# A change to a kernel

A Trainium2 kernel in raw Bass. Each change is traced through the code before it is run; then its result is given, and at the end why.

## The inputs

From the reference program:

~~~python
D_MODEL = 1024
BATCH = 1
SEQ = 512
DEPTH = 1
HEAD_DIM = 128
MIX_WIDTH = D_MODEL
GDN_WIDTH = MIX_WIDTH // 2
RET_WIDTH = MIX_WIDTH - GDN_WIDTH
GDN_HEADS = GDN_WIDTH // HEAD_DIM
RET_HEADS = RET_WIDTH // HEAD_DIM
SHORT_CONV = 4
FFN_CONV = 3
D_FF = ((8 * D_MODEL // 3 + 255) // 256) * 256
CHUNK = 64
RET_ROPE_BASE = 10000.0
EPS = 1e-6
IN_SPLITS = (GDN_WIDTH, GDN_WIDTH, GDN_WIDTH, GDN_WIDTH, GDN_HEADS, GDN_HEADS,
             RET_WIDTH, RET_WIDTH, RET_WIDTH, RET_WIDTH)
IN_COLS = 4 * GDN_WIDTH + 2 * GDN_HEADS + 4 * RET_WIDTH
DEPTH_2 = 2
N_ATTN_HEADS = 8
HEAD_DIM_2 = D_MODEL // 16
ATTN_DIM = N_ATTN_HEADS * HEAD_DIM_2
Q_BLOCK = 128
FORGET_BIAS_MEAN = 3.0
POOL_WINDOWS = (2, 4, 8, 16)
N_POOL_GROUPS = len(POOL_WINDOWS)
POOL_GROUP_DIM = D_MODEL // 8
POOL_DIM = N_POOL_GROUPS * POOL_GROUP_DIM
EVEN_IN_DIM = 3 * ATTN_DIM + N_ATTN_HEADS + POOL_DIM
EVEN_MIX_DIM = ATTN_DIM + POOL_DIM
CONV_DIM = D_MODEL
CONV_WIDTH = 31
D_FF_2 = 2816
def setup_inputs(seed=0):
    out = dict(first_inputs(seed))
    for name, value in second_inputs(seed + 1).items():
        if name != "x":
            out[name + "_2"] = value
    return out
def setup_inputs(seed=0):
    import zlib
    import numpy as np
    out = dict(_drawn_inputs(seed))
    spreads = {}
    factors = {'gdn_norm_w': 5.494,
     'mlp_norm_w': 3.598,
     'even_q_norm_g_2': 5.637,
     'even_k_norm_g_2': 4.501,
     'odd_dw_b_2': 3.266,
     'odd_ln_b_2': 6.625,
     'ffn_conv_b_2': 3.185}
    for name, (base, spread) in spreads.items():
        noise = np.random.default_rng([zlib.crc32(name.encode()), seed]).standard_normal(out[name].shape)
        drawn = base * np.exp(spread * noise) if base else spread * noise
        out[name] = __import__('jax').numpy.asarray(drawn.astype(out[name].dtype))
    for name, factor in factors.items():
        out[name] = (out[name] * factor).astype(out[name].dtype)
    return out
~~~

## The kernel

This version passes the check below. Parts that the changes do not touch are left out, as marked.

~~~python
from collections import namedtuple
from contextlib import ExitStack
import numpy as np
import concourse.bass as bass
from concourse import mybir
F32 = mybir.dt.float32
F32R = mybir.dt.float32r
ALU = mybir.AluOpType
ACT = mybir.ActivationFunctionType
AX = mybir.AxisListType.X
P = 128
S = 512
# ... lines 13 to 18 left out
AH, AD = 8, 64
TAPS_GDN, TAPS_FF, TAPS_DW = 4, 3, 31
# ... lines 21 to 28 left out
RING = 4
NEG = -3.0e38
# ... lines 31 to 33 left out
COLS = dict(attn_norm=DK, mlp_norm=DK, final_norm=DK, even_norm=DK, odd_norm=DK, ffn_norm0=DK, ffn_norm1=DK,
            ln_g=DK, ln_b=DK, dw_b=DK, pool_scale=len(WINDOWS), gdn_norm=1, q_norm=1, k_norm=1,
            a_log=1, ab_bias=1, b_f=1, gdn_conv=12 * TAPS_GDN, mlp_conv=2 * FC * TAPS_FF,
# ... lines 37 to 67 left out
    def give(self, sem):
        self.made[sem] = self.made.get(sem, 0) + 1
        self.newest = sem
        return sem
# ... lines 72 to 76 left out
        self.met[sem] = self.met.get(sem, 0) + k
        return self.met[sem]
def names(**members):
    return namedtuple("Names", members)(**members)
GROUPS = 33 + 2 * DK + (2 * FC + DK) + 17 + 2 * DK + (2 * FC + DK) + 3 * DK + (2 * FC + DK)
ROOT_COUNT = {0: 1, 1: 2, 3: 5, 4: 6, 5: 7}
SMALL = 2 * P
COMMON = 3 * DK * S + RAWS * BLK + 2 * RING * BLK + NCOLS + SMALL + 4 * S + DK + TB + 1
ARENA = 212800 // 4 - COMMON - 24
SEMS = """cols_ready cols_rest consts_ready mix_ready mask_ready decay_ready even_ready out_stored
 hi_ready lo_ready block_done evac eps_ready vec_step act_step
 nh_ready sq_ready nl_ready acc_done stat_done root_done rcol_done rcol_ready wfe_ready
 sqb_ready accb_done second_sum both_roots
# ... lines 90 to 96 stand in the diff
 f_for_act f_logged f_rows att_squared att_summed att_logged att_root att_scaled
 mixed_ready pooled pool_hi pool_low forget_done forget_row forget_read scores_done scored powers weights_ready turned turned_ready
 att_done att_hi att_low
 sigmoid_done conf_glu taps_done taps_used pivot_done pivot_ready
 u_chunks u_square u_squared ln_sums ln_done delta_square delta_ready variance rstd_ready ln_scaled ln_silu ln_hi ln_low""".split()
def allocate(nc, ctx):
    def sb(name, shape, dt=F32):
        return ctx.enter_context(nc.sbuf_tensor(name, shape, dt))
    consts = sb("consts", [P, SMALL])
    return names(
        res=sb("res", [P, DK, S]), nh=sb("nh", [P, DK, S], F32R), nl=sb("nl", [P, DK, S], F32R),
        raw=sb("raw", [P, RAWS, BLK]), wh=sb("wh", [P, RING, BLK], F32R), wl=sb("wl", [P, RING, BLK], F32R),
        cols=sb("cols", [P, NCOLS]), consts=consts, ones=consts[:, 0:P], ident=consts[:, P:2 * P],
        acc=sb("acc", [P, S]), r=sb("r", [P, S]), sq=sb("sq", [P, 2, S]), wfe=sb("wfe", [P, DK]), rcol=sb("rcol", [P, TB]),
        eps=sb("eps", [P, 1]),
        bank=[ctx.enter_context(nc.psum_tensor(f"bank{i}", [P, S], F32)) for i in range(8)],
        raw_ready=[ctx.enter_context(nc.semaphore(f"raw_ready{i}")) for i in range(RAWS)],
        packed=[ctx.enter_context(nc.semaphore(f"packed{i}")) for i in range(KEPT)],
        shifted=[ctx.enter_context(nc.semaphore(f"shifted{i}")) for i in range(KEPT)],
        x_ready=[ctx.enter_context(nc.semaphore(f"x_ready{i}")) for i in range(DK)],
        **{s: ctx.enter_context(nc.semaphore(s)) for s in SEMS})
# ... lines 118 to 124 left out
def tensor_program(c, m1, ff, m2, cf, e):
    n = Counts()
    bank = c.bank
    held = {}
    at = dict(piece=0, group=0)
    def mm(out, lhsT, rhs, start, stop):
        return e.matmul(out, lhsT, rhs, start=start, stop=stop, skip_group_check=True)
    def split_product(out, wh, wl, xh, xl, start, stop):
        mm(out, wh, xh, start, False)
        mm(out, wh, xl, False, False)
        return mm(out, wl, xh, False, stop)
# ... lines 136 to 144 left out
    def piece(j, xh, xl, ks, first=True, last=True, ready=None, base=0):
# ... lines 146 to 148 left out
        for i, k in enumerate(ks):
            if ready is not None:
                e.wait_ge(ready, base + k + 1)
            done = split_product(bank[j][:, :], c.wh[:, g % RING, i * P:(i + 1) * P], c.wl[:, g % RING, i * P:(i + 1) * P],
                                 xh[:, k, :], xl[:, k, :], first and i == 0, last and i == len(ks) - 1)
        done.then_inc(n.give(c.block_done), 1)
    def first_pair():
        at["piece"] += 2
        for j, k in [(0, 0), (0, 1), (1, 0), (1, 1)] + [(j, k) for k in range(2, DK) for j in range(2)]:
# ... lines 158 to 161 left out
            done = split_product(bank[j][:, :], c.wh[:, j, k * P:(k + 1) * P], c.wl[:, j, k * P:(k + 1) * P],
                                 c.nh[:, k, :], c.nl[:, k, :], k == 0, k == DK - 1)
            if k == DK - 1:
                done.then_inc(n.give(c.block_done), 1)
    def token_pieces(ready=None, base=0, between=None, fn=None):
        for w in range(RING):
# ... lines 168 to 172 left out
            for t in range(TB):
                if w == 0:
                    take(t)
                for k in (2 * w, 2 * w + 1):
                    ts, ws = slice(t * P, (t + 1) * P), slice((k % 2) * S, (k % 2 + 1) * S)
                    done = split_product(bank[t][:, :], c.nh[:, k, ts], c.nl[:, k, ts],
                                         c.wh[:, g % RING, ws], c.wl[:, g % RING, ws], k == 0, k == DK - 1)
            done.then_inc(n.give(c.block_done), 1)
            for i in (between or {}).get(w, ()):
                fn(i)
    def token_sums(i, j=7):
        vacate(j)
        e.wait_ge(c.acc_done, (DK - 1) * (i + 1))
        mm(bank[j][:, :], c.ones[:, :], c.acc[:, :], True, True).then_inc(n.give(c.stat_done), 1)
    def root_columns(j):
        for t in range(TB):
            done = mm(bank[j][:, t:t + 1], c.r[0:8, t * P:(t + 1) * P], c.ident[0:8, 0:1], True, True)
        done.then_inc(n.give(c.rcol_done), 1)
    def feed_forward(i):
# ... lines 192 to 198 left out
        for m in range(DK):
# ... lines 200 to 202 left out
            for p, (_, w) in enumerate(DOWN):
                piece(j, ff.yh, ff.yl, range(k0, k0 + w), first=p == 0, last=p == len(DOWN) - 1,
# ... lines 205 to 224 left out
    token_pieces()
    steps = [(h, j) for h in range(HEADS) for j in range(TB)]
    def ret_scores(s):
        h, j = steps[s]
        if s >= 2:
            e.wait_ge(c.ret_weighed, s - 1)
        mm(bank[2 + s % 2][:, 0:S - j * P], m1.rk[:, h, j * P:(j + 1) * P], m1.rq[:, h, j * P:S],
           True, True).then_inc(n.give(c.ret_scored), 1)
    def ret_output(s):
        h, j = steps[s]
        e.wait_ge(c.ret_weighed, s + 1)
        if j == 0 and h >= 2:
# ... lines 237 to 247 stand in the diff
        piece(j, c.nh, c.nl, range(DK))
        if 1 <= i <= 8:
            ret_output(2 * i - 2)
            ret_output(2 * i - 1)
        if i < 8:
            if i == 0:
                vacate(2)
                vacate(3)
                e.wait_ge(c.rope_done, 2 * HEADS)
            ret_scores(2 * i)
            ret_scores(2 * i + 1)
        if i == 1:
            vacate(6)
            e.wait_ge(c.decay_rows, 1)
            for t in range(TB):
                done = e.transpose(bank[6][:, t * 64:(t + 1) * 64], m1.rows[0:64, t * P:(t + 1) * P], c.ident[0:64, 0:64])
            done.then_inc(n.give(c.gcols_done), 1)
        if i == 2:
            for h in (0, 1):
                if h == 1:
                    e.wait_ge(c.gcols_ready, 1)
                mm(bank[7 - h % 2][:, :], m1.select[0:64, h * P:(h + 1) * P], m1.rows[0:64, :], True, True).then_inc(n.give(c.spread), 1)
        if i == 4:
            for h in (2, 3):
                e.wait_ge(c.spread_used, h - 1)
# ... lines 273 to 287 stand in the diff
            done = fn(h, bank[j][:, hs[h]])
        return done
    def chunk_bank(t, g):
        i = 4 * t + g
        if i >= 6:
            e.wait_ge(c.chunk_used, i - 5)
        return 2 + i % 6
# ... lines 295 to 304 stand in the diff
            four(chunk_bank(t, 2), lambda h, o: mm(o, m1.gk[:, h, cs], m1.gq[:, h, cs], True, True)).then_inc(n.give(c.chunk_ready), 1)
            if t == 0:
                e.wait_ge(c.gdn_silu, 12)
            four(chunk_bank(t, 3), lambda h, o: e.transpose(o, m1.gv[:, h, cs], c.ident[:, :])).then_inc(n.give(c.chunk_ready), 1)
        if i >= 6:
            e.wait_ge(c.chunk_used, 4 * TB)
            for t in ((0, 1) if i == 6 else (2, 3)):
                e.wait_ge(c.first_T, t + 1)
                four(2 + t, lambda h, o: e.transpose(o, m1.T[:, t, hs[h]], c.ident[:, :])).then_inc(n.give(c.flipped), 1)
    down_slices(0, m1.yrh, m1.yrl, c.ret_low, 0)
    jobs = [(lv, t) for lv in range(1, LEVELS) for t in range(TB)]
    half = P // 2
    def turn(i):
# ... lines 318 to 324 left out
        for h in range(HEADS):
            done = mm(bank[6 + i % 2][:, h * half:(h + 1) * half], m1.M[:, t, hs[h]], odd_blocks(m1.U[:, t, hs[h]], lv), True, True)
        done.then_inc(n.give(c.z_done), 1)
    def grow(i):
# ... lines 329 to 336 left out
        for h in range(HEADS):
            done = mm(bank[2 + i % 2][:, h * half:(h + 1) * half], m1.T[:, t, hs[h]], m1.Z[i % 3][:, h * half:(h + 1) * half], True, True)
        done.then_inc(n.give(c.grown), 1)
# ... lines 340 to 353 left out
    for t in range(1, TB):
        four(1 + t, lambda h, o: mm(o, m1.kbg[:, t, hs[h]], m1.U[:, t, hs[h]], True, True)).then_inc(n.give(c.nw_done), 1)
    def chunk_sum(t):
# ... lines 357 to 359 left out
        mm(bank[7][:, :], c.ones[:, :], m1.osq, True, True).then_inc(n.give(c.o_summed), 1)
    e.wait_ge(c.nw_ready, TB - 1)
    for t in range(TB):
        if t > 0:
            e.wait_ge(c.state_ready, t)
        for h in range(HEADS):
            o = bank[2][:, hs[h]]
            done = mm(o, m1.U[:, t, hs[h]], m1.vb[:, t, hs[h]], True, t == 0)
            if t > 0:
                done = mm(o, m1.nw[t][:, hs[h]], m1.state[t % 2][:, hs[h]], False, True)
        done.then_inc(n.give(c.u_done), 1)
        down_slices(t % 2, m1.yrh, m1.yrl)
        e.wait_ge(c.u_ready, t + 1)
        if t < TB - 1:
            four(3, lambda h, o: mm(o, m1.kd[:, t, hs[h]], m1.u[:, hs[h]], True, True)).then_inc(n.give(c.ds_done), 1)
        if t >= 2:
            e.wait_ge(c.o_used, t - 1)
        for h in range(HEADS):
            o = bank[4 + t % 2][:, hs[h]]
            if t > 0:
                mm(o, m1.state[t % 2][:, hs[h]], m1.qd[:, h, t * P:(t + 1) * P], True, False)
            done = mm(o, m1.u[:, hs[h]], m1.qk[:, t, hs[h]], t == 0, True)
        done.then_inc(n.give(c.o_done), 1)
# ... lines 383 to 393 left out
    def small_product(lhsT, rhs, done, read, j=7):
# ... lines 395 to 399 left out
        mm(bank[j][:, :], lhsT, rhs, True, True).then_inc(n.give(done), 1)
    def att_sum(i, j=7):
        e.wait_ge(c.att_squared, i + 1)
        small_product(m2.half_ones, m2.hsq[i % 2], c.att_summed, (c.att_logged, i + 1), j)
    def forget(h, j=7):
        e.wait_ge(c.f_rows, 1)
        small_product(m2.select[:, h * P:(h + 1) * P], m2.rows[0:AH, :], c.forget_done, (c.forget_read, h + 1), j)
# ... lines 407 to 409 left out
    def second_sum(w):
        if w == 1:
# ... lines 412 to 414 left out
            mm(bank[6][:, :], c.ones[:, :], m2.accb, True, True).then_inc(n.give(c.stat_done), 1)
# ... lines 416 to 434 left out
    def scores(s):
# ... lines 436 to 442 left out
        for q in range(2):
            lo = q * AD
            mm(bank[2 + q][:, 0:(t + 1) * P], m2.q[lo:lo + AD, p, t * P:(t + 1) * P],
               m2.k[lo:lo + AD, p, 0:(t + 1) * P], True, True).then_inc(n.give(c.scores_done), 1)
    def flip(s):
# ... lines 448 to 453 left out
        for q in range(2):
            e.wait_ge(c.weights_ready, 2 * s + q + 1)
            for j in range(t + 1):
                done = e.transpose(bank[4 + q][:, j * P:(j + 1) * P], m2.p[s % 2][q][:, j * P:(j + 1) * P], c.ident[:, :])
            done.then_inc(n.give(c.turned), 1)
    def output(s):
# ... lines 460 to 465 left out
        for j in range(t + 1):
            for q in range(2):
                lo = q * AD
                done = mm(bank[6][lo:lo + AD, t * P:(t + 1) * P], m2.v[:, j, p * P + lo:p * P + lo + AD],
                          m2.pt[s % 2][q][:, j * P:(j + 1) * P], j == 0, j == t)
        done.then_inc(n.give(c.att_done), 1)
# ... lines 472 to 498 left out
    def taps(ch):
# ... lines 500 to 506 left out
        for m in range(PACKED):
            if ch == DK - 1 and m == PACKED - 1:
                e.wait_ge(c.ln_sums, 1)
                mm(bank[6][:, :], c.ones[:, :], cf.sum1, True, False)
                e.wait_ge(c.ln_sums, 2)
                mm(bank[7][:, :], c.ones[:, :], cf.sum2, True, False)
            for j in range(4):
                at_w = (4 * m + j) * 32
                done = mm(bank[4 + q][32 * j:32 * j + 32, :], cf.packed[:, i, at_w:at_w + 32], cf.shifted[:, i, j, 4 * m:4 * m + S],
                          m == 0, m == PACKED - 1)
        done.then_inc(n.give(c.taps_done), 1)
    for ch in range(DK):
# ... lines 519 to 528 left out
        if ch == LAG + 1:
            e.wait_ge(c.taps_used, 1)
            mm(bank[6][:, :], c.ones[:, :], cf.u[:, 0, :], True, True).then_inc(n.give(c.pivot_done), 1)
# ... lines 532 to 535 left out
    mm(bank[6][:, :], c.ones[:, :], cf.u[:, DK - 1, :], False, True).then_inc(n.give(c.ln_done), 1)
    e.wait_ge(c.u_square, DK)
    mm(bank[7][:, :], c.ones[:, :], c.sq[:, (DK - 1) % 2, :], False, True).then_inc(n.give(c.ln_done), 1)
# ... lines 539 to 543 left out
    for k in range(DK):
        for step, (w, x, ready) in enumerate(((c.wh, cf.yh, c.ln_hi), (c.wl, cf.yh, c.ln_hi), (c.wh, cf.yl, c.ln_low))):
            e.wait_ge(ready, k + 1)
            for j in range(3):
                done = mm(bank[j][:, :], w[:, (g + j) % RING, k * P:(k + 1) * P], x[:, k, :],
                          k == 0 and step == 0, k == DK - 1 and step == 2)
                if k == DK - 1 and step == 2:
                    done.then_inc(n.give(c.block_done), 1)
# ... lines 552 to 556 left out
def scalar_program(c, m1, ff, m2, cf, e):
    n = Counts()
    bank = c.bank
    at = dict(feed=0, group=0)
    def act(out, in_, func, sem, **kw):
        return e.activation(out, in_, func, **kw).then_inc(n.give(sem), 1)
    def settle():
        sem, count = n.latest()
        e.wait_ge(sem, count)
# ... lines 566 to 578 left out
    def root(i):
        e.wait_ge(c.stat_done, n.due(c.stat_done))
        act(c.r[:, :], bank[7][:, :], ACT.Ln, c.act_step, bias=c.eps[:, 0:1], scale=1.0 / D)
        settle()
        act(c.r[:, :], c.r[:, :], ACT.Exp, c.root_done, scale=-0.5)
    def chunk_split(i, k):
# ... lines 585 to 587 left out
        act(c.nh[:, k, :], c.res[:, k, :], ACT.Copy, c.nh_ready, scale=col(c, name, k) if i != 2 else c.wfe[:, k:k + 1])
        if k >= 3:
            e.wait_ge(c.acc_done, (DK - 1) * i + k - 2)
        act(c.acc[:, :] if k == 0 else c.sq[:, k % 2, :], c.res[:, k, :], ACT.Square, c.sq_ready)
        if i == 2:
            if k >= 3:
                e.wait_ge(c.accb_done, k - 2)
            act(ff.accb if k == 0 else ff.sqb[k % 2], c.res[:, k, :], ACT.Square, c.sqb_ready, scale=col(c, "final_norm", k))
    def residual(i, pieces):
        if i is not None:
            e.preload_act_table_set(ROOTS)
        for k in range(DK):
            for _ in range(pieces):
                feed()
# ... lines 602 to 613 stand in the diff
        blocks = 2 * FC
        for b in range(blocks + 2):
            if b < blocks:
                feed()
                if b == 0:
                    root(i)
                group()
                if b >= 4:
                    f = (b - 4) // 2
                    if b % 2 == 0:
                        e.wait_ge(c.glu_done, glus + f + 1)
                    else:
                        e.wait_ge(c.al_ready, lows + f + 1)
                kw = dict(bias=col(c, bias, b)) if bias else {}
                act(ff.conv[:, b % 4, :], ff.pad[:, b % 3, TAPS_FF - 1:], ACT.Identity if bias else ACT.Copy, c.tap_done,
                    scale=col(c, conv, b * TAPS_FF + TAPS_FF - 1), **kw)
# ... lines 630 to 642 left out
    for k in range(DK):
# ... lines 644 to 646 left out
        act(c.nh[:, k, :], c.res[:, k, :], ACT.Copy, c.nh_ready, scale=col(c, NORMS[0], k))
# ... lines 648 to 656 left out
    for s in range(2, 9):
        feed()
        if s == 2:
            e.wait_ge(c.cols_rest, 16)
            act(m1.ea[0:HEADS, :], col(c, "a_log", parts=HEADS), ACT.Exp, c.ea_ready)
        if s == 3:
            e.wait_ge(c.rcol_done, 1)
            act(c.rcol[:, :], bank[6][:, 0:TB], ACT.Copy, c.rcol_ready)
    for w in range(RING):
        feed()
    e.wait_ge(c.gates_for_act, 1)
    act(m1.ln[0:64, :], m1.az[0:64, :], ACT.Exp, c.act_step, scale=-1.0)
    settle()
    act(m1.ln[0:64, :], m1.ln[0:64, :], ACT.Ln, c.gates_logged, bias=1.0)
    at["group"] = 13
    def silu(i):
        y = m1.g[i // HEADS][:, i % HEADS, :]
        e.wait_ge(c.gdn_conv, i + 1)
        act(y, y, ACT.Silu, c.gdn_silu)
# ... lines 676 to 685 stand in the diff
        act(m1.g[i // HEADS][:, i % HEADS, :], m1.pad[:, i % 3, TAPS_GDN - 1:TAPS_GDN - 1 + S], ACT.Copy, c.gdn_tap,
            scale=col(c, "gdn_conv", i * TAPS_GDN + TAPS_GDN - 1))
        if i == 2:
            e.wait_ge(c.gcols_done, 1)
            act(m1.gcols[:, :, :].rearrange("p t r -> p (t r)"), bank[6][:, 0:TB * 64], ACT.Copy, c.gcols_ready)
        if i in (3, 5, 7, 9):
            h = (i - 3) // 2
            e.wait_ge(c.ret_done, TB * h + TB)
            act(m1.oret[:, h, :], bank[4 + h % 2][:, :], ACT.Copy, c.ret_copied)
        if i in (4, 6):
            first = 0 if i == 4 else 2
            e.wait_ge(c.dec_ready, 2 if i == 4 else HEADS + 1)
            for t in range(TB):
                for h in (first, first + 1):
                    act(m1.M[:, t, h * P:(h + 1) * P], m1.M[:, t, h * P:(h + 1) * P], ACT.Exp, c.act_step, scale=-1.0,
                        bias=m1.gcols[:, t, 32 + h:33 + h])
            pair = m1.qk[:, :, first * P:(first + 2) * P]
            act(pair, pair, ACT.Exp, c.act_step)
        if i == 6:
            act(m1.kds[:, :, :], m1.kds[:, :, :], ACT.Exp, c.act_step)
            act(m1.kbgs[:, :, :], m1.kbgs[:, :, :], ACT.Exp, c.act_step)
            act(m1.beta[:, :, :], m1.gcols[:, :, 32:32 + HEADS], ACT.Exp, c.decayed)
        if 1 <= i <= 9:
            silu(i - 1)
        if i in (3, 5):
            for h in ((0, 1) if i == 3 else (2, 3)):
                e.wait_ge(c.spread_taken, h + 1)
                act(m1.qd[:, h, :], bank[7 - h % 2][:, :], ACT.Exp, c.spread_used)
        if i == 8:
            square_heads(m1.gk, 0)
        if i == 9:
# ... lines 717 to 729 stand in the diff
    for i in range(9):
        if i < 8:
            if i:
                feed()
            group()
        if i < HEADS:
            act(c.sq[:, i % 2, :], c.sq[:, i % 2, :], ACT.Silu, c.rg_silu)
        elif i < 8:
            act(m1.gg[:, i - HEADS, :], m1.gg[:, i - HEADS, :], ACT.Silu, c.gg_silu)
        if 1 <= i <= HEADS:
            e.wait_ge(c.ret_mix, i)
            act(m1.yrh[:, i - 1, :], c.sq[:, (i - 1) % 2, :], ACT.Copy, c.ret_hi)
# ... lines 742 to 752 left out
    for t in range(1, TB):
        e.wait_ge(c.nw_done, t)
        act(m1.nw[t], bank[1 + t][:, :], ACT.Copy, c.nw_ready, scale=-1.0)
    def o_root(t):
# ... lines 757 to 759 left out
        act(m1.ort, bank[7][:, :], ACT.Ln, c.o_logged, bias=c.eps[:, 0:1], scale=1.0 / P)
        settle()
        act(m1.ort, m1.ort, ACT.Exp, c.o_rooted, scale=-0.5)
# ... lines 763 to 783 left out
    def att_square(i):
        if i >= 2:
            e.wait_ge(c.att_scaled, i - 1)
        act(m2.hsq[i % 2], (m2.q if i % 2 else m2.k)[:, i // 2, :], ACT.Square, c.att_squared)
    def att_root(i, j=7):
        e.wait_ge(c.att_summed, i + 1)
        act(m2.hsq[i % 2], bank[j][:, :], ACT.Ln, c.att_logged, bias=c.eps[:, 0:1], scale=1.0 / AD)
        settle()
        act(m2.hsq[i % 2], m2.hsq[i % 2], ACT.Exp, c.att_root, scale=-0.5)
    def forget(h, j=7):
# ... lines 794 to 796 left out
        act(m2.nrow[:, h % 4, :], bank[j][:, :], ACT.Copy, c.forget_row, scale=-1.0)
    def pool_high(g):
        e.wait_ge(c.pooled, g + 1)
        act(m2.yph[:, g, :], bank[7][:, :], ACT.Copy, c.pool_hi, scale=col(c, "pool_scale", g))
    for w in range(RING):
        feed()
        if w == 1:
            e.wait_ge(c.stat_done, n.due(c.stat_done))
            act(m2.r1, bank[7][:, :], ACT.Ln, c.act_step, bias=c.eps[:, 0:1], scale=1.0 / D)
            settle()
            act(m2.q1, m2.r1, ACT.Exp, c.act_step, scale=-1.0)
            act(m2.r1, m2.r1, ACT.Exp, c.root_done, scale=-0.5)
            e.wait_ge(c.stat_done, n.due(c.stat_done))
            e.wait_ge(c.second_sum, 1)
            act(m2.q1, m2.q1, ACT.Ln, c.act_step, bias=c.eps[:, 0:1], scale=1.0 / D)
            settle()
            act(m2.q1, m2.q1, ACT.Exp, c.root_done, scale=-0.5)
# ... lines 814 to 817 left out
    act(m2.ln[0:AH, :], m2.az[0:AH, :], ACT.Exp, c.act_step, scale=-1.0)
    settle()
    act(m2.ln[0:AH, :], m2.ln[0:AH, :], ACT.Ln, c.f_logged, bias=1.0)
# ... lines 821 to 831 left out
    def softmax(s):
        w = (s % TB + 1) * P
        for q in range(2):
            e.wait_ge(c.scored, 2 * s + q + 1)
            act(m2.p[s % 2][q][:, 0:w], m2.s[q][:, 0:w], ACT.Exp, c.powers, scale=-1.0, bias=m2.nmax[:, q:q + 1],
# ... lines 837 to 871 left out
    for ch in range(DK):
# ... lines 873 to 879 left out
        if ch == LAG + 1:
            e.wait_ge(c.pivot_done, 1)
            act(cf.pivot, bank[6][:, :], ACT.Copy, c.pivot_ready, scale=1.0 / P)
# ... lines 883 to 891 left out
    act(cf.mr, bank[6][:, :], ACT.Square, c.delta_square, scale=1.0 / D)
    act(cf.delta, bank[6][:, :], ACT.Copy, c.delta_ready, scale=1.0 / D)
    e.wait_ge(c.variance, 1)
    act(cf.rstd, cf.rstd, ACT.Ln, c.act_step, bias=c.eps[:, 0:1])
    settle()
    act(cf.rstd, cf.rstd, ACT.Exp, c.rstd_ready, scale=-0.5)
    e.preload_act_table(ACT.Silu)
    for k in range(DK):
        e.wait_ge(c.ln_scaled, k + 1)
        act(cf.t[k % 3], cf.t[k % 3], ACT.Silu, c.ln_silu, bias=col(c, "ln_b", k), scale=col(c, "ln_g", k))
# ... lines 902 to 912 left out
def vector_program(c, m1, ff, m2, cf, e):
    n = Counts()
    bank = c.bank
    at = dict(feed=0, piece=0)
    def tt(out, a, b, op, sem):
        return e.tensor_tensor(out, a, b, op).then_inc(n.give(sem), 1)
# ... lines 919 to 922 left out
    def stt(out, a, s, b, op0, op1, sem):
        return e.scalar_tensor_tensor(out=out, in0=a, scalar=s, in1=b, op0=op0, op1=op1).then_inc(n.give(sem), 1)
    def clear(t, sem=None, value=0.0):
        e.memset(t, value).then_inc(n.give(sem or c.vec_step), 1)
    def settle():
        sem, count = n.latest()
        e.wait_ge(sem, count)
# ... lines 930 to 940 left out
    def chunk_low(i, k):
        e.wait_ge(c.nh_ready, DK * i + k + 1)
        weight = col(c, NORMS[i], k) if i != 2 else c.wfe[:, k:k + 1]
        stt(c.nl[:, k, :], c.res[:, k, :], weight, c.nh[:, k, :].bitcast(F32), ALU.mult, ALU.subtract, c.nl_ready)
# ... lines 945 to 959 left out
    def feed_forward(i, conv, last=False):
# ... lines 961 to 965 left out
        for b in range(blocks + 2):
# ... lines 967 to 975 left out
            if 1 <= b <= blocks:
# ... lines 977 to 979 left out
                stt(y, x[:, 1:1 + S], col(c, conv, p * TAPS_FF + 1), y, ALU.mult, ALU.add, c.vec_step)
                settle()
                stt(y, x[:, 0:S], col(c, conv, p * TAPS_FF), y, ALU.mult, ALU.add, c.conv_done)
# ... lines 983 to 1002 left out
    clear(c.eps[:, :], c.eps_ready, EPS)
    clear(m1.pad[:, 0:3, 0:TAPS_GDN - 1])
    e.wait_ge(c.cols_ready, 16)
    for k in range(DK):
# ... lines 1007 to 1009 left out
        stt(c.nl[:, k, :], c.res[:, k, :], col(c, NORMS[0], k), c.nh[:, k, :].bitcast(F32), ALU.mult, ALU.subtract, c.nl_ready)
# ... lines 1011 to 1050 left out
    for w in range(RING):
# ... lines 1052 to 1057 left out
        if w == 0:
            rope(7)
            settle()
            clear(m1.rows[0:64, :])
# ... lines 1062 to 1069 left out
    def convolve(i):
        x, y = m1.pad[:, i % 3, :], m1.g[i // HEADS][:, i % HEADS, :]
        e.wait_ge(c.gdn_tap, i + 1)
        for tap in (2, 1, 0):
            stt(y, x[:, tap:tap + S], col(c, "gdn_conv", i * TAPS_GDN + tap), y, ALU.mult, ALU.add,
                c.gdn_conv if tap == 0 else c.vec_step)
            if tap:
                settle()
    def chunk_of_heads(tile, h):
        return tile[:, :, h * P:(h + 1) * P]
    def decay_of(h):
        e.wait_ge(c.spread, h + 1)
        src = bank[7 - h % 2].rearrange("p (t s) -> p t s", s=P)
        gc = m1.gcols[:, :, h:h + 1]
        tt(m1.d, src, gc.to_broadcast([P, TB, P]), ALU.subtract, c.vec_step)
        tt(m1.kds[:, :, h:h + 1], src[:, :, P - 1:P], gc, ALU.subtract, c.spread_taken)
        settle()
# ... lines 1087 to 1098 stand in the diff
            e.wait_ge(c.gdn_conv, i - 2)
        scaled(m1.pad[:, i % 3, TAPS_GDN - 1:TAPS_GDN - 1 + S], i % 2 if i else 6)
        feed()
        if i == 0:
            e.wait_ge(c.gates_logged, 1)
            e.wait_ge(c.ea_ready, 1)
            a, b = slice(0, HEADS), slice(32, 32 + HEADS)
            ts(m1.az[a, :], m1.z[a, :], 0.0, ALU.max, c.vec_step)
            ts(m1.az[b, :], m1.z[b, :], 0.0, ALU.min, c.vec_step)
            settle()
            tt(m1.az[a, :], m1.az[a, :], m1.ln[a, :], ALU.add, c.vec_step)
            tt(m1.rows[b, :], m1.az[b, :], m1.ln[b, :], ALU.subtract, c.vec_step)
            settle()
            ts(m1.az[a, :], m1.az[a, :], m1.ea[a, :], ALU.mult, c.vec_step, -1.0, ALU.mult)
            settle()
            for t in range(TB):
                cs = slice(t * P, (t + 1) * P)
                e.tensor_tensor_scan(m1.rows[a, cs], c.ones[a, :], m1.az[a, cs], 0.0, ALU.mult, ALU.add).then_inc(
# ... lines 1117 to 1121 left out
        if i in (3, 5):
            e.wait_ge(c.gcols_ready, 1)
            if i == 3:
                e.wait_ge(c.mask_ready, 16)
                decay_of(0)
                settle()
                decay_of(1)
            else:
                decay_of(2)
                settle()
                decay_of(3)
                tt(m1.kbgs[:, :, :], m1.gcols[:, :, 0:HEADS], m1.gcols[:, :, 32:32 + HEADS], ALU.add, c.dec_ready)
        if i == 7:
            e.wait_ge(c.decayed, 1)
            ts(m1.cd[:, :, :], m1.qd[:, :, :].rearrange("p h (t s) -> p t h s", s=P)[:, :, :, P - 1], 1.0, ALU.mult, c.vec_step)
        if i >= 1:
            convolve(i - 1)
        if i == 11:
# ... lines 1140 to 1145 stand in the diff
    def chunk(t):
        def src(g):
            e.wait_ge(c.chunk_ready, 4 * t + g + 1)
            return bank[2 + (4 * t + g) % 6]
        b = heads_view(src(0)[:, :])
        tt(heads_view(m1.kbg[:, t, :]), b, over_tokens(m1.kbgs[:, t, :]), ALU.mult, c.vec_step)
        tt(heads_view(m1.kd[:, t, :]), b, over_tokens(m1.kds[:, t, :]), ALU.mult, c.chunk_used)
        tt(m1.M[:, t, :], src(1)[:, :], m1.M[:, t, :], ALU.mult, c.chunk_used)
        tt(m1.qk[:, t, :], src(2)[:, :], m1.qk[:, t, :], ALU.mult, c.chunk_used)
        tt(heads_view(m1.vb[:, t, :]), heads_view(src(3)[:, :]), over_tokens(m1.beta[:, t, :]), ALU.mult, c.chunk_used)
    def first_inverse(t):
        tt(heads_view(m1.T[:, t, :]), heads_view(m1.M[:, t, :]), m1.level0.unsqueeze(1).to_broadcast([P, HEADS, P]), ALU.mult, c.vec_step)
        settle()
        tt(heads_view(m1.T[:, t, :]), ident, heads_view(m1.T[:, t, :]), ALU.subtract, c.first_T)
    def ret_low(h):
        e.wait_ge(c.ret_hi, h + 1)
        tt(m1.yrl[:, h, :], c.sq[:, h % 2, :], m1.yrh[:, h, :].bitcast(F32), ALU.subtract, c.ret_low)
    for i in range(9):
        if i < 8:
            arrive()
            if i < HEADS:
                if i >= 2:
                    ret_low(i - 2)
                    settle()
                scaled(c.sq[:, i % 2, :], i % 2)
# ... lines 1171 to 1177 stand in the diff
        if 1 <= i <= TB:
            e.wait_ge(c.rg_silu, i)
            if i == 1:
                e.wait_ge(c.head_scaled, 12)
            tt(c.sq[:, (i - 1) % 2, :], c.sq[:, (i - 1) % 2, :], m1.oret[:, i - 1, :], ALU.mult, c.ret_mix)
            chunk(i - 1)
        if i == TB:
            ret_low(2)
        if i == TB + 1:
            ret_low(3)
            settle()
            e.wait_ge(c.mask_ready, 32)
            first_inverse(0)
            first_inverse(1)
        if i == TB + 2:
            first_inverse(2)
            first_inverse(3)
            for h in range(HEADS):
                tt(m1.qd[:, h, :], m1.qd[:, h, :], m1.gq[:, h, :], ALU.mult, c.vec_step)
# ... lines 1197 to 1218 left out
    def o_mix(t):
# ... lines 1220 to 1222 left out
        stt(m1.o[t % 2], bank[4 + t % 2][:, :], col(c, "gdn_norm"), m1.ort, ALU.mult, ALU.mult, c.o_used)
        settle()
        tt(heads_view(m1.o[t % 2]), heads_view(m1.o[t % 2]), m1.gg[:, :, t * P:(t + 1) * P], ALU.mult, c.o_mix)
    def o_low(t):
        e.wait_ge(c.o_hi, t + 1)
        cs = slice(t * P, (t + 1) * P)
# ... lines 1229 to 1273 left out
    def rest(chunks):
        for k in chunks:
            stt(c.res[:, k, :], c.res[:, k, :], col(c, "final_norm", k), m2.r1, ALU.mult, ALU.mult, c.vec_step)
    def att_scale(i):
        e.wait_ge(c.att_root, i + 1)
        x = (m2.q if i % 2 else m2.k)[:, i // 2, :]
        stt(x, x, m2.qs[:, 0:1] if i % 2 else col(c, "k_norm"), m2.hsq[i % 2], ALU.mult, ALU.mult, c.att_scaled)
    def forget(h, j=7):
        e.wait_ge(c.forget_row, h + 1)
        stt(heads_view(m2.ndiag[:, h % 4, :]), heads_view(bank[j][:, :]), -1.0,
            m2.causal.unsqueeze(1).to_broadcast([P, TB, P]), ALU.mult, ALU.add, c.forget_read)
    def pool(g):
# ... lines 1286 to 1295 left out
        stt(m2.mixed, x[:, 16:], 1.0 / window, u, ALU.mult, ALU.subtract, c.vec_step)
        settle()
        tt(m2.mixed[:, 0:16], x[:, 16:32], m2.count[:, g * 16:(g + 1) * 16], ALU.mult, c.vec_step)
        settle()
        tt(m2.mixed[:, 0:16], m2.mixed[:, 0:16], u[:, 0:16], ALU.subtract, c.mixed_ready)
    def pool_low(g):
        e.wait_ge(c.pool_hi, g + 1)
        stt(m2.ypl[:, g, :], bank[7][:, :], col(c, "pool_scale", g), m2.yph[:, g, :].bitcast(F32),
# ... lines 1304 to 1326 left out
    ts(m2.qs[:, :], col(c, "q_norm"), float(AD) ** -0.5, ALU.mult, c.vec_step)
# ... lines 1328 to 1342 left out
    e.tensor_tensor_scan(m2.rows[0:AH, :], m2.unit[0:AH, :], z, 0.0, ALU.mult, ALU.add).then_inc(n.give(c.f_rows), 1)
# ... lines 1344 to 1356 left out
    def softmax(s):
        p, t = s // TB, s % TB
        lo, hi = t * P, (t + 1) * P
        for q in range(2):
# ... lines 1361 to 1364 left out
            src, out, nmax, part = bank[2 + q], m2.s[q], m2.nmax[:, q:q + 1], m2.part[:, q:q + 1]
            if t:
                settle()
                lowest(out[:, 0:lo], src[:, 0:lo], m2.nrow[:, h % 4, 0:lo], -NEG, part, c.vec_step)
                settle()
            lowest(out[:, lo:hi], src[:, lo:hi], m2.ndiag[:, h % 4, lo:hi], part if t else -NEG, nmax, c.scored)
# ... lines 1371 to 1412 left out
    def last_taps(ch):
        x, y = cf.pad[:, ch % 2, :], cf.y[:, ch % KEPT, :]
        for tap in range(TAPS_DW - 1, 4 * PACKED - 1, -1):
# ... lines 1416 to 1419 left out
            else:
                stt(y, x[:, tap:tap + S], w, y, ALU.mult, ALU.add, c.vec_step)
# ... lines 1422 to 1479 left out
    stt(cf.rstd, bank[7][:, :], 1.0 / D, cf.mr, ALU.mult, ALU.subtract, c.variance)
# ... lines 1481 to 1507 left out
def sync_program(c, m1, m2, cf, d, out, e):
    n = Counts()
    def load(to, src, sem):
        e.dma_start(to, src).then_inc(sem, 16)
# ... lines 1512 to 1540 left out
    for s in range(3, NPIECES):
# ... lines 1542 to 1544 left out
        if s == 6:
            load(m1.masks, d["masks"], c.mask_ready)
            load(m1.decay_all, d["decay"], c.decay_ready)
        if s == 32:
            e.wait_ge(c.head_scaled, 12)
            load(m1.all_levels, d["levels"], c.mask_ready)
# ... lines 1551 to 1564 left out
def build(nc, d, out):
    with ExitStack() as ctx:
# ... lines 1567 to 1573 left out
        def slots(A, first, count=None):
            if count is None:
                return A[:, first * S:(first + 1) * S]
            return A[:, first * S:(first + count) * S].rearrange("p (k s) -> p k s", s=S)
        A = arena(ctx, "mixer1", 0, arena=([P, ARENA], F32))["arena"]
        small, at = {}, SLOTS * S
        for name, shape in dict(gcols=(TB, 64), kds=(TB, HEADS), kbgs=(TB, HEADS), beta=(TB, HEADS), cd=(TB, HEADS)).items():
            w = shape[0] * shape[1]
            small[name] = A[:, at:at + w].rearrange("p (a b) -> p a b", b=shape[1])
            at += w
        small["ea"] = A[:, at:at + 1]
        low = slots(A, 35)
        m1 = names(
            rq=slots(A, 0, 4), rk=slots(A, 4, 4), rv=slots(A, 8, 4), decay=slots(A, 12, 4), pt=slots(A, 16, 3),
# ... lines 1588 to 1599 stand in the diff
            nw=[None, slots(A, 34), slots(A, 22), slots(A, 31)], state=[slots(A, 16), slots(A, 17)], u=slots(A, 7),
            o=[slots(A, 5), slots(A, 6)], ort=slots(A, 4), osq=c.sq[:, 0, :], **small,
            **arena(ctx, "ret_low", 18 * S, yrl=([P, HEADS, S], F32R)), **arena(ctx, "ret_high", 35 * S, yrh=([P, HEADS, S], F32R)),
            **arena(ctx, "gdn_low", 23 * S, ygl=([P, HEADS, S], F32R)), **arena(ctx, "gdn_high", 43 * S, ygh=([P, HEADS, S], F32R)))
        own = arena(ctx, "ff", 0, yh=([P, FC, S], F32R), yl=([P, FC, S], F32R), pad=([P, 3, TAPS_FF - 1 + S], F32),
                    conv=([P, 4, S], F32))
        ff = names(sqb=[own["conv"][:, 0, :], own["conv"][:, 1, :]], accb=own["conv"][:, 2, :], **own)
        B = arena(ctx, "even", 0, arena=([P, ARENA], F32))["arena"]
        small, at = {}, 49 * S
        for name, w in dict(causal=P, sums=P + len(WINDOWS) * 16, qs=1, nmax=2, sum=2, rsum=2, part=2).items():
            small[name] = B[:, at:at + w]
            at += w
        assert at <= 50 * S
        def with_past(first):
            return B[:, first * S:first * S + 2 * (16 + S)].rearrange("p (k s) -> p k s", s=16 + S)
        m2 = names(
            q=slots(B, 0, 4), k=slots(B, 4, 4), v=slots(B, 8, 4), nrow=slots(B, 12, 4), ndiag=slots(B, 16, 4),
            hsq=[slots(B, 20), slots(B, 21)], q1=slots(B, 22), s=[slots(B, 22), slots(B, 23)],
            z=slots(B, 24), az=slots(B, 25), ln=slots(B, 26), unit=slots(B, 27),
            p=[[slots(B, 24), slots(B, 25)], [slots(B, 26), slots(B, 27)]], r1=slots(B, 28),
            pt=[[c.sq[:, 0, :], c.sq[:, 1, :]], [c.acc[:, :], slots(B, 28)]],
            select=B[0:AH, 29 * S:31 * S], rows=slots(B, 31), pool=with_past(33), win=with_past(37), mixed=slots(B, 48),
            wpool=B[:, 50 * S:51 * S].rearrange("p (k s) -> p k s", s=P), accb=ff.accb,
            half_ones=small["sums"][:, 0:P], count=small["sums"][:, P:], **small,
# ... lines 1624 to 1638 left out
            tensor_program(c, m1, ff, m2, cf, e)
        @block.scalar
        def _(e):
            scalar_program(c, m1, ff, m2, cf, e)
        @block.vector
        def _(e):
            vector_program(c, m1, ff, m2, cf, e)
        @block.sync
        def _(e):
            sync_program(c, m1, m2, cf, d, out, e)
def shape_constants():
    i = np.arange(P)
    out = dict(consts=np.concatenate([np.ones((P, P)), np.eye(P)], 1))
# ... lines 1652 to 1658 stand in the diff
    levels = []
    for lv in range(LEVELS):
        a, b = i[:, None] >> lv, i[None, :] >> lv
        mask = ((a >> 1) == (b >> 1)) * (a == b + 1) * 1.0
        levels.append(mask if lv == 0 else mask.T[:, (i >> lv) % 2 == 1])
    out["levels"] = np.concatenate(levels, 1)
    angle = 1.0 / (10000.0 ** np.linspace(0.0, 1.0, P // 2, dtype=np.float32).astype(np.float64))
    phase = (np.arange(S, dtype=np.float32)[None, :] * np.repeat(angle, 2).astype(np.float32)[:, None]).astype(np.float64)
    out["tables"] = np.concatenate([np.cos(phase), np.where(i % 2, 1.0, -1.0)[:, None] * np.sin(phase)], 1)
    rel = np.arange(S)[None, :] - i[:, None]
    out["decay"] = np.concatenate([np.where(rel >= 0, np.exp(rel * np.log(1.0 - 2.0 ** (-5.0 - h))), 0.0) * P ** -0.5
                                   for h in range(HEADS)], 1)
    return {k: np.ascontiguousarray(v.astype(np.float32)) for k, v in out.items()}
def lay_out(a):
    def blocks(w, order=None):
        k, m = w.shape[0] // P, w.shape[1] // P
        t = w.reshape(k, P, m, P).transpose(2, 1, 0, 3)
        return np.ascontiguousarray((t if order is None else t[order]).reshape(-1, P, k * P))
    def token_blocks(w):
        return np.ascontiguousarray(w.reshape(4, 2, P, S).transpose(0, 2, 1, 3).reshape(4, P, 2 * S))
    def narrow(parts):
        w = np.zeros((D, P), np.float32)
        for at, v in parts:
            w[:, at:at + v.shape[1]] = v
        return np.ascontiguousarray(w.reshape(DK, P, P).transpose(1, 0, 2).reshape(1, P, DK * P))
# ... lines 1684 to 1688 left out
    def padded(v):
        out = np.zeros((P, 1), np.float32)
# ... lines 1691 to 1694 left out
    gq, gk, gv, gg = (w[:, i * g:(i + 1) * g] for i in range(4))
    ab = w[:, 4 * g:4 * g + 2 * HEADS]
    rq, rk, rv, rg = (w[:, 4 * g + 2 * HEADS + i * g:4 * g + 2 * HEADS + (i + 1) * g] for i in range(4))
    d = dict(x=np.ascontiguousarray(a["x"][0].T.reshape(DK, P, S).transpose(1, 0, 2)))
    d["w_in"] = np.concatenate([blocks(rq), blocks(rk), token_blocks(rv), blocks(gk), blocks(gq), blocks(gv), blocks(rg),
# ... lines 1700 to 1702 left out
    pairs = np.arange(2 * FC).reshape(2, FC).T.reshape(-1)
# ... lines 1704 to 1714 left out
    d["even_in"] = np.concatenate([token_blocks(v)] + [part[n][i:i + 1] for n, i in EVEN_BLOCKS])
    d["f"] = narrow([(0, w[:, 3 * S:3 * S + AH])])
    d["wpool"] = np.ascontiguousarray(a["even_w_pool_2"][0].transpose(1, 0, 2))
    d["out_att"], d["out_pool"] = blocks(a["even_w_out_2"][0][:S]), blocks(a["even_w_out_2"][0][S:])
    d["pw1"] = blocks(a["odd_w_pw1_2"][0], np.arange(2 * DK).reshape(2, DK).T.reshape(-1))
    d["pw2"] = blocks(a["odd_w_pw2_2"][0])
    dw = a["odd_dw_w_2"][0][:4 * PACKED].reshape(PACKED, 4, DK, 4, 32)
    packed = np.zeros((DK, 4, 32, PACKED, 4, 32), np.float32)
    i = np.arange(32)
    packed[:, :, i, :, :, i] = dw.transpose(4, 2, 1, 0, 3)
    d["packed"] = packed.reshape(DK, P, PACKED * P)
    twice = lambda v: np.concatenate([v, v])[:, None]
    cols = dict(attn_norm=vector(a["attn_norm_w"][0]), mlp_norm=vector(a["mlp_norm_w"][0]),
# ... lines 1728 to 1735 left out
                gdn_conv=taps(a["gdn_conv_w"][0], np.array([4, 5, 6, 7, 0, 1, 2, 3, 8, 9, 10, 11])),
# ... lines 1737 to 1739 left out
    d["cols"] = np.ascontiguousarray(np.concatenate([cols[m] for m in COLS], 1))
    d.update(shape_constants())
    return d
def kernel(**inputs):
# ... lines 1744 to 1747 left out
    for name, a in lay_out({k: np.asarray(v) for k, v in inputs.items()}).items():
# ... lines 1749 to 1753 left out
    got = np.asarray(r.results[0]["out"])
    return np.ascontiguousarray(got.transpose(1, 0, 2).reshape(D, S).T)[None]
~~~

## The check

Each version is built for the chip and then run in the instruction-level simulator with its race detector on. The run must end, and the outputs must be finite and agree with the reference within bounds. A version can fail by a data race, a semaphore race, a deadlock, NaN or inf, wrong values, a read of memory that it has not written, or a refusal by the build. The simulator fills memory that was never written with NaN and refuses most reads of bytes that still belong to an earlier tile.

## Change 1, to the kernel above

~~~diff
--- before.py
+++ after.py
@@ -90,7 +90,7 @@
  tap_done conv_done silu_done glu_done ah_ready al_ready
  ea_ready gates_for_act gates_logged rope_done
  ret_scored ret_weighed ret_done ret_copied decay_rows gcols_done gcols_ready spread spread_taken spread_used dec_ready decayed
- gdn_tap gdn_conv gdn_silu head_squared head_summed head_logged head_root head_scaled
+ gdn_tap gdn_conv gdn_silu head_squared head_summed head_root head_spread head_scaled
  chunk_ready chunk_used first_T flipped first_U rg_silu gg_silu ret_mix ret_hi ret_low
  z_done z_ready grown level_done T_flipped T_ready nw_done nw_ready u_done u_ready ds_done state_ready
  o_done o_squared o_summed o_logged o_rooted o_used o_mix o_hi gdn_low
@@ -237,11 +237,22 @@
             e.wait_ge(c.ret_copied, h - 1)
         mm(bank[4 + h % 2][:, j * P:S], m1.rv[:, j, h * P:(h + 1) * P], m1.pt[:, s % 3, 0:S - j * P],
            j == 0, j == TB - 1).then_inc(n.give(c.ret_done), 1)
-    def head_sum(i):
-        e.wait_ge(c.head_squared, i + 1)
-        if i >= 6:
-            e.wait_ge(c.head_logged, i - 5)
-        mm(bank[m1.sum_bank[i % 6]][:, :], c.ones[:, :], m1.hsq[i], True, True).then_inc(n.give(c.head_summed), 1)
+    def head_sums(g):
+        e.wait_ge(c.head_squared, 4 * g + 4)
+        if g == 2:
+            e.wait_ge(c.head_root, 1)
+        for q in range(4):
+            done = mm(bank[6 + g % 2][32 * q:32 * q + 32, :], c.ones[:, 0:32], m1.hsq[4 * g + q], True, True)
+        done.then_inc(n.give(c.head_summed), 1)
+    def head_factors(g):
+        e.wait_ge(c.mask_ready, 16)
+        e.wait_ge(c.head_root, g + 1)
+        if g:
+            e.wait_ge(c.head_scaled, 4 * g)
+        for q in range(4):
+            rows = slice(32 * q, 32 * q + 32)
+            done = mm(bank[2 + q][:, :], m1.leads[rows, :], m1.hsq[4 * g][rows, :], True, True)
+        done.then_inc(n.give(c.head_spread), 1)
     for i in range(12):
         j = i % 2 if i else 6
         take(j)
@@ -273,15 +284,14 @@
                 mm(bank[7 - h % 2][:, :], m1.select[0:64, h * P:(h + 1) * P], m1.rows[0:64, :], True, True).then_inc(n.give(c.spread), 1)
         if i == 9:
             e.wait_ge(c.spread_used, HEADS)
-            for q in range(4):
-                head_sum(q)
+            head_sums(0)
         if i == 10:
             e.wait_ge(c.ret_copied, HEADS)
-            for q in range(4, 6):
-                head_sum(q)
+            head_factors(0)
+            head_sums(1)
         if i == 11:
-            for q in range(6, 12):
-                head_sum(q)
+            head_factors(1)
+            head_sums(2)
     hs = [slice(h * P, (h + 1) * P) for h in range(HEADS)]
     def four(j, fn):
         for h in range(HEADS):
@@ -295,10 +305,11 @@
     for i in range(8):
         take(i % 2)
         piece(i % 2, c.nh, c.nl, range(DK))
+        if i == 0:
+            head_factors(2)
         if 1 <= i <= TB:
             t, cs = i - 1, slice((i - 1) * P, i * P)
             if t == 0:
-                e.wait_ge(c.head_logged, 12)
                 e.wait_ge(c.head_scaled, 12)
             four(chunk_bank(t, 0), lambda h, o: e.transpose(o, m1.gk[:, h, cs], c.ident[:, :])).then_inc(n.give(c.chunk_ready), 1)
             four(chunk_bank(t, 1), lambda h, o: mm(o, m1.gk[:, h, cs], m1.gk[:, h, cs], True, True)).then_inc(n.give(c.chunk_ready), 1)
@@ -602,12 +613,6 @@
             group()
             if i is not None:
                 chunk_split(i, k)
-    def head_root(src, dst, logged, rooted, count, scale):
-        for q in range(count):
-            act(dst(q), src(q), ACT.Ln, logged, bias=c.eps[:, 0:1], scale=scale)
-        settle()
-        for q in range(count):
-            act(dst(q), dst(q), ACT.Exp, rooted, scale=-0.5)
     def feed_forward(i, conv, bias):
         taps, glus, convs = n.made.get(c.tap_done, 0), n.met.get(c.glu_done, 0), n.met.get(c.conv_done, 0)
         lows = n.met.get(c.al_ready, 0)
@@ -676,10 +681,11 @@
     def square_heads(src, first):
         for q in range(4):
             act(m1.hsq[first + q], src[:, q, :], ACT.Square, c.head_squared)
-    def roots_of(first, count, scale):
-        e.wait_ge(c.head_summed, first + count)
-        head_root(lambda q: bank[m1.sum_bank[(first + q) % 6]][:, :], lambda q: m1.hsq[first + q], c.head_logged, c.head_root,
-                  count, scale)
+    def head_roots(g, scale):
+        e.wait_ge(c.head_summed, g + 1)
+        act(m1.hsq[4 * g], bank[6 + g % 2][:, :], ACT.Ln, c.act_step, bias=c.eps[:, 0:1], scale=scale)
+        settle()
+        act(m1.hsq[4 * g], m1.hsq[4 * g], ACT.Exp, c.head_root, scale=-0.5)
     for i in range(12):
         feed()
         group()
@@ -717,13 +723,11 @@
             e.preload_act_table_set(ROOTS)
             e.wait_ge(c.ret_copied, HEADS)
             square_heads(m1.oret, 4)
+            head_roots(0, 1.0)
         if i == 10:
             square_heads(m1.gq, 8)
-            roots_of(0, 4, 1.0)
-        if i == 11:
-            roots_of(4, 2, 1.0 / P)
-    roots_of(6, 2, 1.0 / P)
-    roots_of(8, 4, 1.0)
+            head_roots(1, 1.0 / P)
+    head_roots(2, 1.0)
     feed()
     for q in (9, 10, 11):
         silu(q)
@@ -1087,12 +1091,12 @@
         tt(chunk_of_heads(m1.M, h), m1.d, m1.above.unsqueeze(1).to_broadcast([P, TB, P]), ALU.max, c.vec_step)
         tt(chunk_of_heads(m1.qk, h), m1.d, m1.below.unsqueeze(1).to_broadcast([P, TB, P]), ALU.min, c.dec_ready)
     def head_scale(i):
-        e.wait_ge(c.head_root, i + 1)
-        x = (m1.gk, m1.oret, m1.gq)[i // 4][:, i % 4, :]
+        e.wait_ge(c.head_spread, i // 4 + 1)
+        x, factors = (m1.gk, m1.oret, m1.gq)[i // 4][:, i % 4, :], bank[2 + i % 4][:, :]
         if i // 4 == 2:
-            stt(x, x, float(P) ** -0.5, m1.hsq[i], ALU.mult, ALU.mult, c.head_scaled)
+            stt(x, factors, float(P) ** -0.5, x, ALU.mult, ALU.mult, c.head_scaled)
         else:
-            tt(x, x, m1.hsq[i], ALU.mult, c.head_scaled)
+            tt(x, factors, x, ALU.mult, c.head_scaled)
     for i in range(12):
         arrive()
         if i >= 3:
@@ -1140,6 +1144,8 @@
             for q in range(4):
                 head_scale(q)
     convolve(11)
+    for q in range(4, 8):
+        head_scale(q)
     ident = c.ident.unsqueeze(1).to_broadcast([P, HEADS, P])
     def over_tokens(t):
         return t.unsqueeze(2).to_broadcast([P, HEADS, P])
@@ -1171,7 +1177,7 @@
             else:
                 scaled(m1.gg[:, i - HEADS, :], i % 2)
             if i == 0:
-                for q in range(4, 12):
+                for q in range(8, 12):
                     head_scale(q)
                 settle()
             feed()
@@ -1588,12 +1594,13 @@
             decay_all=A[:, 12 * S:16 * S], ropes=[slots(A, 19 + i) for i in range(4)],
             g=[slots(A, 23, 4), slots(A, 27, 4), slots(A, 31, 4)], gk=slots(A, 23, 4), gq=slots(A, 27, 4), gv=slots(A, 31, 4),
             pad=A[:, 35 * S:35 * S + 3 * (TAPS_GDN - 1 + S)].rearrange("p (k s) -> p k s", s=TAPS_GDN - 1 + S),
-            masks=A[:, 39 * S - 2 * P:39 * S], above=A[:, 39 * S - 2 * P:39 * S - P], below=A[:, 39 * S - P:39 * S],
+            masks=A[:, 39 * S - 3 * P:39 * S], leads=A[:, 39 * S - 3 * P:39 * S - 2 * P],
+            above=A[:, 39 * S - 2 * P:39 * S - P], below=A[:, 39 * S - P:39 * S],
             qd=slots(A, 39, 4), M=slots(A, 43, 4), qk=slots(A, 47, 4),
             tables=A[:, 43 * S:45 * S], cos=slots(A, 43), sin=slots(A, 44), z=slots(A, 45), az=slots(A, 46), ln=slots(A, 47),
             select=slots(A, 42),
             rows=slots(A, 22), d=c.sq[:, 0, :].rearrange("p (t s) -> p t s", s=P),
-            hsq=[slots(A, i) for i in (19, 20, 21, 22, 16, 17, 4, 5, 12, 13, 14, 15)], sum_bank=(6, 7, 2, 3, 4, 5),
+            hsq=[slots(A, i) for i in (19, 20, 21, 22, 16, 17, 4, 5, 12, 13, 14, 15)],
             oret=slots(A, 0, 4), kbg=slots(A, 4, 4), kd=slots(A, 8, 4), vb=slots(A, 12, 4), gg=slots(A, 0, 4),
             all_levels=A[:, 16 * S:17 * S], level0=A[:, 16 * S:16 * S + P], levels=A[:, 16 * S + P:17 * S],
             T=slots(A, 23, 4), U=slots(A, 27, 4), Z=[slots(A, 31 + i) for i in range(3)],
@@ -1652,7 +1659,7 @@
     out["select"] = np.concatenate([np.repeat((i == h)[:, None] * 1.0, P, 1) for h in range(HEADS)], 1)
     out["even_select"] = np.concatenate([np.repeat((i == h)[:AH, None] * 1.0, P, 1) for h in range(AH)], 1)
     out["causal"] = np.where(i[None, :] <= i[:, None], 0.0, NEG)
-    out["masks"] = np.concatenate([np.where(i[None, :] < i[:, None], 0.0, -NEG), np.where(i[None, :] >= i[:, None], 0.0, NEG)], 1)
+    out["masks"] = np.concatenate([np.repeat((i % 32 == 0)[:, None] * 1.0, P, 1), np.where(i[None, :] < i[:, None], 0.0, -NEG), np.where(i[None, :] >= i[:, None], 0.0, NEG)], 1)
     t = np.arange(16)
     count = np.concatenate([np.repeat((1.0 / np.minimum(t + 1, w))[None], P, 0) for w in WINDOWS], 1)
     out["even_sums"] = np.concatenate([(i[:, None] // AD == i[None, :] // AD) * 1.0, count], 1)
~~~

### Trace

1. Hunks in order.
   - Semaphores: `head_logged` goes, `head_spread` comes.
   - Tensor: `head_sum` becomes `head_sums(g)`, four 32-column matmuls into one of banks 6/7. New `head_factors(g)` writes banks 2..5 from `m1.leads` and `hsq[4*g]`.
   - Tensor calls: sums 0 at i=9, factors 0 and sums 1 at i=10, factors 1 and sums 2 at i=11, factors 2 at i=0 of the next loop. The wait `head_logged, 12` goes.
   - Scalar: helper `head_root` removed; `head_roots(g, scale)` at i=9, i=10 and after the loop.
   - Vector: `head_scale` reads bank 2+i%4; heads 4..7 move to after `convolve(11)`, and 8..11 stay in the next loop.
   - Arena: `masks` grows to 3*P with `leads` first; `sum_bank` goes. Host: the `masks` array gains the lead block.

2. Arithmetic of `head_sums`. `ones[:, 0:32]` is [128,32] and `hsq` is [128,512], so the output is 32 partitions by 512 fp32, one whole bank width. q=0..3 land at partitions 0, 32, 64, 96, so all 128 are written. Does `start=True` for q=1 wipe q=0? The Trainium skill's PSUM page limits the clear to the written quadrants of that bank, and each group is one matmul anyway. All rows of quadrant q hold the sum for head 4g+q.

3. Arithmetic of `head_factors`. `leads[rows, :]` is [32,128], with ones only in row 32q (`i % 32 == 0`). The product over K=32 is `hsq[4g][32q, s]` on every output partition. The other 31 rows multiply finite numbers by 0. Scales are 1.0, 1/P, 1.0 for gk, oret, gq, as in the removed calls. `stt(x, factors, P**-0.5, x, mult, mult)` equals the old product, and the tensor_tensor form also agrees.

4. Legality. Operands at partitions 0, 32, 64, 96 with 32 rows: is 96 allowed? The TensorE page gives row tiles at 0/32/64/96, both operands share `rows`, and the output starts at 0. Four row tiles could run together, and the PSUM page forbids different row tiles in one bank at the same time; here tile q always goes to bank 2+q. `ones` and `hsq` are plain fp32. `head_scale` has one PSUM input and one SBUF input, with SBUF output, which is legal for VectorE. How the builder checks partition 96 for an operand is not printed.

5. `leads` memory. `pad` occupies 3*515 = 1545 words from 35S, ending at 38S+9. `leads` starts at 39S-384 = 38S+128. `qd` starts at 39S. No overlap while pad is live. The host concatenation is leads, above, below, matching the three views. One DMA fills all 384 columns, and the tensor engine waits `mask_ready, 16` before reading. `yrh` covers slots 35..38, so head 3 of it overwrites leads: scalar writes it after `ret_mix, 4`, which follows vector's `head_scale(8..11)`, hence `head_spread` 3, hence the last leads read.

6. Is the `mask_ready` wait ambiguous? The second increment (levels) is issued by sync only after `head_scaled, 12`, which needs `head_spread` 3, which follows all three tensor waits. At each of them only the masks load can have supplied the 16.

7. Progress, first group. Scalar squares gk at i=8 (`head_squared` 4). Tensor at i=9 has `spread_used` 4 from scalar i=3 and i=5, then issues sums 0 into bank 6. Scalar at i=9 copies pad 9, which needs piece 9; it then squares oret (8) and waits `head_summed, 1`. Tensor between piece 9 and sums 0 needs nothing from scalar later than i=8. No cycle.

8. Middle group. Tensor i=10: `ret_copied` 4, `head_root` 1 from scalar i=9, factors 0; then `head_squared` 8, sums 1 into bank 7. Scalar i=10 squares gq (12), then waits `head_summed, 2`. Its tap increment was given earlier in the iteration, so vector can reach i=11 and convolve(10).

9. Last groups. Tensor i=11 needs `head_root` 2 (scalar i=10) and `head_scaled` 4 (vector i=11, needing `head_spread` 1 from tensor i=10). Does vector's `feed()` at i=11 wait for the tensor? The ring lines are left out; piece 11 is already finished before the tensor stops at this wait. Then sums 2 needs `head_squared` 12 and `head_root` 1. Scalar finishes its i=11 tap, then `head_roots(2)`. Vector does convolve(11), then heads 4..7 on `head_spread` 2, giving `head_scaled` 8. In the next loop the tensor runs piece 0, then factors 2 on `head_root` 3 and `head_scaled` 8. Vector's arrival already needs piece 0, then heads 8..11 give 12. Sync's and tensor's waits for 12 are met.

10. PSUM reuse. Banks 2/3 before factors 0: `ret_output` waited for every `ret_weighed`. Banks 4/5: `ret_copied, HEADS`. Between factors: `head_scaled, 4*g`, so all four reads are over. Bank 6 before sums 2: `head_root, 1`, which follows the Ln read through `settle()`. Bank 7 before sums 1: `spread_used, HEADS`, with scalar itself waiting `spread_taken`. Chunks then use banks 2..7 with `head_logged` gone: could bank 6 or 7 still be read by Ln? `head_scaled, 12` implies `head_spread` 3, which implies `head_root` 3. Closed.

11. SBUF reuse. `hsq[4g]` is rewritten by Ln after `head_summed` of its group; the TensorE page says MATMULs complete in order, so the last increment covers the four. Ln to Exp is joined by `settle()`; Exp to tensor by `head_root`. Later owners: slot 19 (`yrl`) is written by vector after `head_spread` 3; slot 16 by the levels load after `head_scaled` 12; slot 12 (`vb`) after chunk_ready, behind the same wait. oret is scaled in place only after its squares were consumed.

12. Consumers. Vector's multiply by oret waits `head_scaled, 12` at i=1; the tensor's gk reads wait for 12 as well. `head_root` now reaches 3, and every printed wait on it asks for 1, 2 or 3. A use of `head_logged` in unseen lines cannot be checked; no printed line keeps one.

13. Weighing. No race, cycle, unwritten read or wrong factor was found. The riskiest new access is factors g overwriting banks 2..5 under vector's reads, closed by `e.wait_ge(c.head_scaled, 4 * g)`, with the final handover closed by `head_scaled, 12`. The remaining doubt is the builder's treatment of a 32-row operand at partition 96, which the Trainium skill lists as legal. The forecast is a pass.

Verdict before the run: it passes the check (chance of passing: 80 in 100).

### Result

The version passed the check.

## Why change 1 passed

A near version failed with a data race:

~~~text
PsumBankConflict: PSUM bank conflict (core 0): DVE READ(bank2) and the earlier PE WRITE(bank2) both use PSUM bank 2, partitions 0-31, and nothing orders them: the earlier instruction is PE instruction #690 and engine DVE is only synchronized with PE instructions through #689.
Prior Instruction I-855 :  PE Matmult wait:S[head_scaled]>=8 out=[dt.float32@bank2_set:[[512, 128], [1, 512]]] in=[dt.float32@mixer1_arena_set+6144:[[26437, 32], [1, 512]], dt.float32@mixer1_arena_set+19584:[[26437, 32], [1, 128]]] start_tensor_calc=True stop_tensor_calc=True tile_size=(32, 128) tile_position=(0, 0) 
[cut]
~~~

From that version to this one:

~~~diff
--- before.py
+++ after.py
@@ -1178,5 +1178,5 @@
                 scaled(m1.gg[:, i - HEADS, :], i % 2)
             if i == 0:
-                for q in range(4, 12):
+                for q in range(8, 12):
                     head_scale(q)
                 settle()
~~~

The easiest place to break is the reuse of banks 2 to 5 by `head_factors(2)`. The tensor side is held by `e.wait_ge(c.head_scaled, 4 * g)`, which at g=2 is 8. That wait protects the banks only if the eighth increment is vector's last read of group 1. This version makes it so: heads 4 to 7 are scaled once, after `convolve(11)`, and the later loop is `for q in range(8, 12):`, whose first call waits for `head_spread` 3. So the read after the rewrite is ordered too.

The near version kept `range(4, 12)`, so heads 4 to 7 ran a second time. The repeat waits only for `head_spread` 2, already met, and reads bank 2 while tensor, released by `wait:S[head_scaled]>=8`, writes it. The message names that writer: its input at +6144 is slot 12, `hsq[8]`, and +19584 is `leads`. The DVE instruction is cut; likely it is the repeated `head_scale(4)`.

The rule comes from the message and the PSUM page: two engines on one bank and quadrant need an order. The repeat would also multiply `oret` a second time, by whichever factors the banks then hold (inferred; the message does not show it).

On a chip. No chip run of this version is shown, and a pass in the simulator leaves that open.

The trace in hindsight. The forecast was right. Step 9 decided it: it counts `head_scaled` as 4, 8 and 12, with heads 8 to 11 read only after factors 2. Step 10 adds that "all four reads are over" at each `head_scaled, 4*g`, which is the ordering that the near version lost. Step 4 left open the builder's view of a 32-row operand at partition 96; the pass settles that it builds and simulates. Step 9 left the ring waits in `feed()` unseen, and step 12 left unseen uses of `head_logged`; the pass settles both for this run.

To carry over. When a batch of PSUM reads moves to an earlier place, check that the old loop no longer repeats them: a wait on the reader's count protects the next write only if no read of that group comes after the counted increment, and each read must wait for its own group's write.
